# A change to a kernel

A Trainium2 kernel in raw Bass. Each change is traced through the code before it is run; then its result is given, and at the end why.

## The inputs

From the reference program:

~~~python
D_MODEL = 2048
BATCH = 1
SEQ = 256
DEPTH = 1
POOL_WIDTH = D_MODEL // 2
POOL_WINDOWS = (2, 4, 8, 16)
N_POOL_GROUPS = len(POOL_WINDOWS)
POOL_GROUP = POOL_WIDTH // N_POOL_GROUPS
N_Q_HEADS = 16
N_KV_HEADS = 4
GROUP = N_Q_HEADS // N_KV_HEADS
HEAD_DIM = D_MODEL // N_Q_HEADS
NSA_WIDTH = N_Q_HEADS * HEAD_DIM
KV_WIDTH = N_KV_HEADS * HEAD_DIM
CMP_BLOCK = 32
CMP_STRIDE = 16
CMP_HIDDEN = 2 * HEAD_DIM
SEL_BLOCK = 64
N_SEL = 16
WINDOW = 512
Q_BLOCK = 128
ROPE_THETA = 10000.0
EPS = 1e-6
NEG = -1e30
FORCE = 1e6
N_BRANCHES = 2
IN_SPLITS = (POOL_WIDTH, POOL_WIDTH, NSA_WIDTH, KV_WIDTH, KV_WIDTH, KV_WIDTH, KV_WIDTH,
             KV_WIDTH, KV_WIDTH, NSA_WIDTH, 3 * N_Q_HEADS)
D_IN = sum(IN_SPLITS)
CHUNK = 64
N_MEM = 256
N_BRANCH = 3
D_CONV = D_MODEL // 2
CONV_WIDTH = 31
ATTN_HEAD_DIM = 64
D_ATTN = D_MODEL // 2
N_ATTN_HEADS = D_ATTN // ATTN_HEAD_DIM
LEFT_CHUNKS = 8
BAND = LEFT_CHUNKS + 1
MAX_REL = 256
N_MEM_HEADS = 4
D_MEM = D_MODEL // 2
def setup_inputs(seed=0):
    out = dict(first_inputs(seed))
    for name, value in second_inputs(seed + 1).items():
        if name != "x":
            out[name + "_2"] = value
    return out
def setup_inputs(seed=0):
    import zlib
    import numpy as np
    out = dict(_drawn_inputs(seed))
    spreads = {}
    factors = {'cmp_pe_k': 8.0,
     'cmp_w1_k': 2.922,
     'cmp_w2_k': 2.794,
     'cmp_pe_v': 6.514,
     'b_merge': 8.0,
     'mem_norm_g_2': 8.0,
     'gate_b_2': 4.125,
     'conv_b_2': 14.578,
     'conv_ln_b_2': 29.385,
     'rel_bias_2': 25.253,
     'ffn_conv_b_2': 11.954,
     'conv_ln_g_2': 8.0,
     'ffn_norm_g_2': 4.615}
    for name, (base, spread) in spreads.items():
        noise = np.random.default_rng([zlib.crc32(name.encode()), seed]).standard_normal(out[name].shape)
        drawn = base * np.exp(spread * noise) if base else spread * noise
        out[name] = __import__('jax').numpy.asarray(drawn.astype(out[name].dtype))
    for name, factor in factors.items():
        out[name] = (out[name] * factor).astype(out[name].dtype)
    return out
~~~

## The kernel

This version passes the check below. Parts that the changes do not touch are left out, as marked.

~~~python
from contextlib import ExitStack
import numpy as np
import concourse.bass as bass
from concourse import mybir
F32 = mybir.dt.float32
F32R = mybir.dt.float32r
ALU = mybir.AluOpType
ACT = mybir.ActivationFunctionType
AX = mybir.AxisListType
P = 128
T = 256
D = 2048
KD = D // P
POOL_WIDTH = 1024
HEADS, KV_HEADS, HEAD_DIM = 16, 4, 128
# ... lines 16 to 21 stand in the diff
D_CONV, CONV_WIDTH = 1024, 31
D_ATTN, A_HEADS, A_DIM, CHUNK, MAX_REL = 1024, 16, 64, 64, 256
N_MEM, M_HEADS, M_DIM = 256, 4, 256
D_FF = 5632
FFN_TAPS = 3
UNIT = 256
TILE_K = 8
C_UPOOL = 0
C_GPOOL = C_UPOOL + POOL_WIDTH
C_Q = C_GPOOL + POOL_WIDTH
C_KC = C_Q + D
C_VC = C_KC + KV_WIDTH
C_KS = C_VC + KV_WIDTH
C_VS = C_KS + KV_WIDTH
C_KW = C_VS + KV_WIDTH
C_VW = C_KW + KV_WIDTH
C_GNSA = C_VW + KV_WIDTH
C_GBR = C_GNSA + D
# ... lines 40 to 55 left out
CONSTS = [("ident", P), ("ones", P), ("eps", 1), ("pad", 7), ("cos", T), ("sin", T), ("cos_c", 16), ("sin_c", 16),
          ("mask1", 512), ("mask0", 288), ("rowvalid", 2), ("rcnt", 64)]
# ... lines 58 to 62 left out
def shape_constants():
    c = np.zeros((P, NCONST), np.float32)
    def put(name, v):
        at, n = CONST_AT[name]
        c[:v.shape[0], at:at + v.shape[1]] = v
    half = HEAD_DIM // 2
# ... lines 69 to 74 left out
    put("ident", np.eye(P, dtype=np.float32))
# ... lines 76 to 79 left out
    co, si = tables(np.arange(16) * CMP_STRIDE + CMP_BLOCK - 1)
# ... lines 81 to 86 left out
    def cmp_mask(q0):
        n = np.arange(16)[None, :]
        ok = (n * CMP_STRIDE + CMP_BLOCK - 1 <= q0 + q) & (n < N_CMP)
        return np.where(ok, 0.0, NEG).astype(np.float32)
    put("mask0", np.concatenate([causal, causal, cmp_mask(0), cmp_mask(P)], 1))
    put("rowvalid", np.concatenate([q >= CMP_BLOCK - 1, q + P >= CMP_BLOCK - 1], 1).astype(np.float32))
    r = np.zeros((P, 4, 16), np.float32)
    for g, w in enumerate((2, 4, 8, 16)):
        r[:, g, :] = 1.0 / np.minimum(np.arange(16) + 1, w)
    put("rcnt", r.reshape(P, 64))
    put("eps", np.full((P, 1), EPS, np.float32))
    return c
class Queue:
    def __init__(self, sem):
        self.sem, self.count, self.steps, self.seen = sem, 0, [], {}
    def wait(self, *tokens):
        for sem, value in tokens:
            if value > self.seen.get(sem.name, 0):
                self.seen[sem.name] = value
                self.steps.append((sem, value))
    def run(self, fn, *tokens):
        self.wait(*tokens)
        self.count += 1
        self.steps.append(lambda e: fn(e).then_inc(self.sem, 1))
        return self.sem, self.count
    def dma(self, out, in_, sem_count, *tokens):
        self.wait(*tokens)
        sem_count[1] += 16
        sem = sem_count[0]
        self.steps.append(lambda e: e.dma_start(out, in_).then_inc(sem, 16))
# ... lines 117 to 123 left out
def two_blocks(nc, A, out):
    with ExitStack() as ctx:
# ... lines 126 to 133 left out
        def at(name, kb, shape, dt=F32):
            names[0] += 1
            size = 4 * int(np.prod(shape[1:]))
            assert kb * KB + size <= ARENA, (name, kb, size)
            return nc.alloc_sbuf_tensor_at(f"{name}_{names[0]}", shape, dt, offset=base + int(kb * KB)).ap()
        RAW, HI, LO = 3, 3, 3
        raw = [at("w_raw", 8 * i, [P, TILE_K * UNIT]) for i in range(RAW)]
        w_hi = [at("w_hi", 24 + 8 * i, [P, TILE_K * UNIT], F32R) for i in range(HI)]
        w_lo = [at("w_lo", 48 + 8 * i, [P, TILE_K * UNIT], F32R) for i in range(LO)]
        RB, RA, RC, RD, RX = 72, 104, 136, 152, 168
# ... lines 144 to 150 left out
        def const(name, p0=0, p1=P):
            a, n = CONST_AT[name]
            return consts[p0:p1, a:a + n]
        ident, ones = const("ident"), const("ones")
        banks = [ctx.enter_context(nc.psum_tensor(f"bank{i}", [P, 512], F32)) for i in range(8)]
        main = banks[:3]
        SA, SB, TA, TB, OB = banks[3:8]
        d_vec, d_const = [sem("d_vec"), 0], [sem("d_const"), 0]
        d_x = [[sem(f"d_x{i}"), 0] for i in range(2)]
        t_vec = act.dma(vecs, A["vecs"], d_vec)
        t_const = act.dma(consts, A["consts"], d_const)
# ... lines 162 to 164 left out
        hl_free = [None] * HI
        ready = []
        loaded = []
        def load_tile():
            i = len(loaded)
            src = tiles[i]
            nk, n = src.shape[1], src.shape[2]
            dst = raw[i % RAW][:, 0:nk * n].rearrange("p (k n) -> p k n", n=n)
            loaded.append((dst, sp.dma(dst, src, d_raw[i % RAW], *raw_free[i % RAW])))
        def split_tile():
            i = len(ready)
            while len(loaded) < min(i + RAW, len(tiles)):
                load_tile()
            src, t_load = loaded[i]
            nk, n = src.shape[1], src.shape[2]
            hi = w_hi[i % HI][:, 0:nk * n].rearrange("p (k n) -> p k n", n=n)
            lo = w_lo[i % LO][:, 0:nk * n].rearrange("p (k n) -> p k n", n=n)
            free = [hl_free[i % HI]] if hl_free[i % HI] else []
            t_hi = act.run(lambda e: e.activation(hi, src, ACT.Copy), t_load, *free)
            t_lo = dve.run(lambda e: e.tensor_tensor(lo, src, hi.bitcast(F32), ALU.subtract), t_hi, t_load, *free)
            raw_free[i % RAW] = [t_hi, t_lo]
            ready.append((hi, lo, t_hi, t_lo))
            if len(loaded) < len(tiles):
                load_tile()
        class Split:
            def __init__(self, name, kb_hi, kb_lo, nk, n=T):
                self.hi = at(name + "_hi", kb_hi, [P, nk, n], F32R)
                self.lo = at(name + "_lo", kb_lo, [P, nk, n], F32R)
                self.made = [None] * nk
            def make(self, k0, k1, src, *tokens):
                hi, lo = self.hi[:, k0:k1, :], self.lo[:, k0:k1, :]
                t_hi = act.run(lambda e: e.activation(hi, src, ACT.Copy), *tokens)
                t_lo = dve.run(lambda e: e.tensor_tensor(lo, src, hi.bitcast(F32), ALU.subtract), t_hi, *tokens)
                for k in range(k0, k1):
                    self.made[k] = (t_hi, t_lo)
                return t_hi, t_lo
        bank_free = {}
        def take(bank):
            return bank_free.get(bank.name, ())
        def give(bank, *tokens):
            bank_free[bank.name] = tokens
        def products(hi, lo, kk, moving, k, dst, cols, first):
            def fn(e):
                a = moving.hi[:, k, :]
                e.matmul(dst, hi[:, kk, cols], a, start=first, stop=True, skip_group_check=True)
                e.matmul(dst, hi[:, kk, cols], moving.lo[:, k, :], start=False, stop=True, skip_group_check=True)
                return e.matmul(dst, lo[:, kk, cols], a, start=False, stop=True, skip_group_check=True)
            return fn
        def products_token(hi, lo, kk, moving, k, dst, tok, n, first):
            def fn(e):
                a = moving.hi[:, k, tok]
                e.matmul(dst, a, hi[:, kk, 0:n], start=first, stop=True, skip_group_check=True)
# ... lines 217 to 228 stand in the diff
                tiles.append(view[:, a:b, :])
            jobs.append(dict(parts=parts, n=n, moving=moving, evac=evac, kind=kind, before=before, after=after, k0=k0,
                             last_use=last_use))
        def advance():
            for g in list(side):
                try:
                    next(g)
                except StopIteration:
                    side.remove(g)
        def later(n, g):
            for _ in range(n):
                yield
            return (yield from g)
        def finish(*gens):
            while any(g in side for g in gens):
                advance()
        def spawn(g):
            side.append(g)
            return g
        def drive():
            at_tile = 0
            for j, job in enumerate(jobs):
# ... lines 251 to 257 stand in the diff
                    while len(ready) < min(at_tile + 1 + LOOK, len(tiles)):
                        split_tile()
# ... lines 260 to 266 stand in the diff
                            first = a == 0 and o == 0 and kk == 0
# ... lines 268 to 276 stand in the diff
                                tok = pe.run(f)
                            else:
                                pe.steps.append(f)
                    hl_free[at_tile % HI] = tok
                    at_tile += 1
                    if b < job["parts"][-1][1]:
                        advance()
                give(bank, *job["evac"](bank, tok))
                if job["after"]:
                    job["after"](tok)
                advance()
            while side:
                advance()
# ... lines 290 to 295 left out
        def column_sum(src, bank, *tokens):
            return pe.run(lambda e: e.matmul(bank[:, 0:T], ones, src, start=True, stop=True), t_const, *tokens, *take(bank))
        def inverse_std(t_sum, bank, n):
            eps = const("eps")
            t = act.run(lambda e: e.activation(rstd, bank[:, 0:T], ACT.Sqrt, bias=eps, scale=1.0 / n), t_sum, t_const, last(dve))
            give(bank, t)
            return dve.run(lambda e: e.reciprocal(rstd, rstd), t)
        def mean_square(src, tokens):
            for j in range(KD // 2):
# ... lines 305 to 309 left out
                if j == 0:
                    t = dve.run(lambda e, a=a, b=b: e.tensor_tensor(sumsq, a, b, ALU.add), t_sq, last(pe))
                else:
                    t = dve.run(lambda e, a=a: e.tensor_tensor(sumsq, sumsq, a, ALU.add), t_sq, t)
                    t = dve.run(lambda e, b=b: e.tensor_tensor(sumsq, sumsq, b, ALU.add), t)
# ... lines 315 to 317 left out
            t_sum = column_sum(sumsq, TB, t)
            yield
            return inverse_std(t_sum, TB, D)
        def rms_norm(src, tokens, gain, dst, split, *split_free):
            t_rstd = yield from mean_square(src, tokens)
            done = []
            for j in range(KD // 2):
                d = dst[:, 2 * j:2 * j + 2, :] if dst is not None else sq[j % 2]
                free = sq_read[j % 2] if dst is None else ()
# ... lines 327 to 329 left out
                if split is not None:
                    t_hl = split.make(2 * j, 2 * j + 2, d, t, *split_free)
                    if dst is None:
                        sq_read[j % 2] = t_hl
                done.append((t,))
                if j % 2:
                    yield
            return done
        xT, memT = A["x"], A["mem"]
        chunked = lambda ap: ap.rearrange("(k p) t -> p k t", p=P)
        x_sb = at("x", RC, [P, KD, T])
        h = Split("h", RA, RA + 16, KD)
        t_x = []
        for j in range(4):
            t_x += [[sp.dma(x_sb[:, 4 * j:4 * j + 4, :], chunked(xT)[:, 4 * j:4 * j + 4, :], [sem(f"d_xin{j}"), 0])]] * 2
        q1 = at("q", RB, [P, HEADS, T])
        k_sel = at("k_sel", RB + 16, [P, KV_HEADS, T])
        k_win = at("k_win", RB + 20, [P, KV_HEADS, T])
        v_sel = at("v_sel", RB + 24, [P, 2, KV_WIDTH])
# ... lines 349 to 355 stand in the diff
        kc_t = at("kc", FREE1 + 14.25, [P, KV_HEADS, 16])
        gate6 = at("gate6", FREE1 + 14.5, [P, HEADS, 6])
        hid = at("hid", FREE1 + 14.875, [P, 2, KV_HEADS * N_CMP])
        vc_t = at("vc", FREE1 + 15.375, [16, KV_HEADS, HEAD_DIM])
        tmp_free = [(), ()]
        t_half = []
        def halve_biases():
            for name in ("b_merge", "gate_b"):
                a, n = VEC_AT[name]
                v = vecs[:, a:a + n]
                t_half.append(dve.run(lambda e, v=v: e.tensor_scalar(v, v, 0.5, None, ALU.mult), t_vec))
        halve_biases()
        rope_turn = [0]
        def rope_to(dst, note):
            def evac(bank, tok):
                i = rope_turn[0] % 2
                rope_turn[0] += 1
                sw = evac_tmp[i]
                z = bank[:, :].rearrange("p (c t) -> p c t", c=2)
                cos = const("cos").unsqueeze(1).broadcast_to([P, 2, T])
                sin = const("sin").unsqueeze(1).broadcast_to([P, 2, T])
                act.run(lambda e: e.copy(sw[0:64, :, :], z[64:128, :, :]), tok, *tmp_free[i])
                t_sw = act.run(lambda e: e.copy(sw[64:128, :, :], z[0:64, :, :]))
                t0 = dve.run(lambda e: e.tensor_tensor(dst, z, cos, ALU.mult), tok, t_sw, t_const)
                t1 = dve.run(lambda e: e.tensor_tensor(sw, sw, sin, ALU.mult), t_sw)
                t2 = dve.run(lambda e: e.tensor_tensor(dst, dst, sw, ALU.add), t0, t1)
                tmp_free[i] = (t2,)
                note.append(t2)
                return t_sw, t0
            return evac
        def to_sbuf(dst, scale=1.0, note=None):
            def evac(bank, tok):
                src = bank[:, :].rearrange("p (c t) -> p c t", c=2)
                t = act.run(lambda e: e.activation(dst, src, ACT.Copy, scale=scale), tok)
                if note is not None:
                    note.append(t)
                return (t,)
            return evac
        g_h = spawn(rms_norm(x_sb, t_x, "norm_w", None, h))
        def first_norm():
# ... lines 396 to 400 left out
            finish(g_h)
        w_in = A["w_in"]
        rows = (0, D)
        n_raw = [[], []]
        for s, col in enumerate((C_KC, C_VC)):
            for u in range(2):
                unit(w_in, rows, col + u * UNIT, h, to_sbuf(raw_c[s][:, 2 * u:2 * u + 2, :], note=n_raw[s]),
                     before=first_norm if s == 0 and u == 0 else None,
# ... lines 409 to 411 left out
        cmp_out = {}
        def blocks(s):
            name = ("pe_k", "pe_v")[s]
            kb4 = kb.rearrange("p l (h n) -> p l h n", h=KV_HEADS)
            t_kb = []
            for l in range(CMP_BLOCK):
                src = raw_c[s][:, :, l:l + CMP_STRIDE * (N_CMP - 1) + 1:CMP_STRIDE]
                t = pool.run(lambda e, l=l, src=src: e.tensor_scalar(kb4[:, l, :, :], src, vec(name, l), None, ALU.add),
                             *n_raw[s], t_vec, *kb_free[0])
                if l % 8 == 7:
                    t_kb.append(t)
            yield
            while s == 1 and "cmp0" not in cmp_out:
                yield
            for i in range(4):
                yield
# ... lines 428 to 444 stand in the diff
            return evac
# ... lines 446 to 454 stand in the diff
                def mm(e):
                    for f in range(2):
                        m = e.matmul(ps, w2_sb[0][:, f, :], hid[:, f, :], start=f == 0, stop=f == 1)
                    return m
                t = pe.run(mm, cmp_out["hid0"], t_w2[0], *take(TA))
                cmp_out["hid_read"] = t
                z = ps.rearrange("p (h n) -> p h n", h=KV_HEADS)
                shape = [P, KV_HEADS, N_CMP]
                cos = const("cos_c")[:, 0:N_CMP].unsqueeze(1).broadcast_to(shape)
                sin = const("sin_c")[:, 0:N_CMP].unsqueeze(1).broadcast_to(shape)
                yield
                t_z = dve.run(lambda e: e.memset(kc_t, 0.0))
                act.run(lambda e: e.activation(kc_sw[0:64], z[64:128], ACT.Copy, scale=0.5), t)
                t_sw = act.run(lambda e: e.activation(kc_sw[64:128], z[0:64], ACT.Copy, scale=0.5))
                t0 = dve.run(lambda e: e.scalar_tensor_tensor(kc_raw2, z, 0.5, cos, ALU.mult, ALU.mult), t, t_sw, t_const)
                t1 = dve.run(lambda e: e.tensor_tensor(kc_sw, kc_sw, sin, ALU.mult), t_sw)
                t2 = dve.run(lambda e: e.tensor_tensor(kc_t[:, :, 0:N_CMP], kc_raw2, kc_sw, ALU.add), t0, t1, t_z)
                give(TA, t_sw, t0)
                cmp_out["kc"] = t2
            else:
                def mm(e):
                    for hh in range(KV_HEADS):
                        for f in range(2):
                            m = e.matmul(TA[0:N_CMP, hh * P:(hh + 1) * P], hid[:, f, hh * N_CMP:(hh + 1) * N_CMP],
                                         w2_sb[1][:, f, :], start=f == 0, stop=f == 1)
                    return m
                t = pe.run(mm, cmp_out["hid1"], t_w2[1], *take(TA))
                yield
                t = act.run(lambda e: e.activation(vc_t[0:N_CMP], TA[0:N_CMP, :].rearrange("p (h n) -> p h n", h=KV_HEADS),
                                                   ACT.Copy, scale=0.5), t)
                give(TA, t)
                cmp_out["vc"] = t
        def start_blocks(s):
            g_blocks[s] = spawn(blocks(s))
        for u in range(2):
            unit(w_in, rows, C_KS + u * UNIT, h, rope_to(k_sel[:, 2 * u:2 * u + 2, :], n_k))
        for u in range(2):
# ... lines 492 to 498 stand in the diff
            unit(w_in, rows, C_VS + u * UNIT, h, to_sbuf(v_sel[:, :, u * UNIT:(u + 1) * UNIT], note=n_k), kind="token")
# ... lines 500 to 520 stand in the diff
                cmp_unit(1)
            unit(w_in, rows, C_Q + u * UNIT, h, rope_to(q1[:, 2 * u:2 * u + 2, :], n_q),
                 after=(lambda tok: spawn(attention1())) if u == 7 else None)
        SC1 = HEAD_DIM ** -0.5
        s_free, head_done = [(), ()], [None] * HEADS
        pt_free = [()]
        def head1(hd):
            kv, b = hd // (HEADS // KV_HEADS), hd % 2
            S = s_buf[b]
            st = stats[:, 16 * b:16 * b + 16]
            mx, sm = st[:, 0:6], st[:, 6:12]
            q0_, q1_ = q1[:, hd, 0:P], q1[:, hd, P:T]
            def score(e):
# ... lines 534 to 539 left out
            t_s = pe.run(score, n_q[hd // 2], *n_k, cmp_out["kc"], *take(SA), *take(SB))
            yield
            t_a = dve.run(lambda e: e.scalar_tensor_tensor(S[:, 0:512], SA[:, :], SC1, const("mask1"), ALU.mult, ALU.add),
                          t_s, *s_free[b])
            t_b = dve.run(lambda e: e.scalar_tensor_tensor(S[:, 512:800], SB[:, 0:288], SC1, const("mask0"), ALU.mult, ALU.add))
            give(SA, t_a)
            give(SB, t_b)
# ... lines 547 to 552 left out
            for i, (o, n) in enumerate(segs):
# ... lines 554 to 557 left out
            t = dve.run(lambda e: e.tensor_tensor(sm, sm, gate6[:, hd, :], ALU.mult), t, cmp_out["gates"])
            for i, m, n in groups:
                v = S[:, segs[i][0]:segs[i][0] + m * n].rearrange("p (m n) -> p m n", m=m)
                c = sm[:, i:i + m].unsqueeze(2).broadcast_to([P, m, n])
                t_p = dve.run(lambda e, v=v, c=c: e.tensor_tensor(v, v, c, ALU.mult), t)
            yield
            def flip(e):
                e.transpose(TA[:, 0:P], S[:, 512:640], ident)
                e.transpose(TA[:, P:2 * P], S[:, 0:P], ident)
                e.transpose(TA[:, 2 * P:3 * P], S[:, 640:768], ident)
                e.transpose(TA[:, 3 * P:4 * P], S[:, 256:384], ident)
                e.transpose(TB[:, 0:P], S[:, P:2 * P], ident)
                e.transpose(TB[:, P:2 * P], S[:, 384:512], ident)
                e.transpose(TB[0:16, 2 * P:3 * P], S[:, 768:784], ident)
                return e.transpose(TB[0:16, 3 * P:4 * P], S[:, 784:800], ident)
            t_t = pe.run(flip, t_p, *take(TA), *take(TB))
            s_free[b] = (t_t,)
            yield
            pt = pt_buf
            t0 = act.run(lambda e: e.copy(pt[:, 0:512], TA[:, :]), t_t, *pt_free[0])
            t1 = dve.run(lambda e: e.tensor_copy(pt[:, 512:768], TB[:, 0:256]), t_t, *pt_free[0])
            t2 = dve.run(lambda e: e.tensor_copy(pt[0:16, 768:1024], TB[0:16, 256:512]))
            give(TA, t0)
            give(TB, t1, t2)
            yield
            def values(e):
                c = slice(kv * P, (kv + 1) * P)
                e.matmul(OB[:, 0:T], v_sel[:, 0, c], pt[:, 0:256], start=True, stop=False, skip_group_check=True)
                e.matmul(OB[:, 0:T], v_win[:, 0, c], pt[:, 256:512], start=False, stop=False, skip_group_check=True)
                e.matmul(OB[:, 0:T], vc_t[0:N_CMP, kv, :], pt[0:N_CMP, 768:1024], start=False, stop=False, skip_group_check=True)
                e.matmul(OB[:, P:T], v_sel[:, 1, c], pt[:, 512:640], start=False, stop=False, skip_group_check=True)
                return e.matmul(OB[:, P:T], v_win[:, 1, c], pt[:, 640:768], start=False, stop=True, skip_group_check=True)
            t_v = pe.run(values, t0, t1, t2, *n_k, cmp_out["vc"], *take(OB))
            pt_free[0] = (t_v,)
            yield
            t_o = act.run(lambda e: e.copy(q1[:, hd, :], OB[:, 0:T]), t_v)
            give(OB, t_o)
            head_done[hd] = t_o
        def attention1():
            for hd in range(HEADS):
                g = spawn(head1(hd))
# ... lines 599 to 605 left out
        pooled = Split("pooled", FREE1 + 23.375, FREE1 + 25.375, 2)
        ypool = Split("ypool", RD, RD + 8, 8)
        pool_free = {"pu": (), "pp": (), "split": ()}
        n_pg = []
        def gpool_evac(j):
            def evac(bank, tok):
                th = evac_tmp[j % 2]
                z = bank[:, :].rearrange("p (c t) -> p c t", c=2)
                t = act.run(lambda e: e.activation(th, z, ACT.Tanh, scale=0.5), tok, *tmp_free[j % 2])
                t = dve.run(lambda e: e.scalar_tensor_tensor(pgate[:, 2 * j:2 * j + 2, :], th, 1.0, z, ALU.add, ALU.mult),
                            t, *kb_free[0], last(pool))
                tmp_free[j % 2] = (t,)
                n_pg.append(t)
                return (t,)
            return evac
        def upool_evac(g):
            def evac(bank, tok):
                w = 2 << g
                z = bank[:, :].rearrange("p (c t) -> p c t", c=2)
                t_u = act.run(lambda e: e.copy(pu, z), tok, *pool_free["pu"], cmp_out["vc"])
                src, t_prev = pu, t_u
                free = pool_free["pp"]
                for i in range(g + 1):
                    d = 1 << i
                    dst = pp[i % 2]
                    t0 = dve.run(lambda e, s=src, o=dst, d=d: e.tensor_tensor(o[:, :, d:], s[:, :, d:], s[:, :, :T - d], ALU.add),
                                 t_prev, *free)
                    t_prev = dve.run(lambda e, s=src, o=dst, d=d: e.tensor_copy(o[:, :, 0:d], s[:, :, 0:d]), t_prev, t0)
                    src = dst
                rc = const("rcnt")[:, 16 * g:16 * g + 16].unsqueeze(1).broadcast_to([P, 2, 16])
                ta = dve.run(lambda e, s=src: e.tensor_tensor(s[:, :, 0:16], s[:, :, 0:16], rc, ALU.mult), t_prev, t_const)
# ... lines 637 to 644 left out
        def mix_evac(g):
            def evac(bank, tok):
# ... lines 647 to 653 left out
                t_hl = ypool.make(2 * g, 2 * g + 2, y, t, *kb_free[0], cmp_out["kb_read"])
# ... lines 655 to 657 left out
        for j in range(4):
            unit(w_in, rows, C_GPOOL + j * UNIT, h, gpool_evac(j))
            if j >= 1:
                unit(A["pool_mix"][j - 1], (0, UNIT), 0, pooled, mix_evac(j - 1))
            unit(w_in, rows, C_UPOOL + j * UNIT, h, upool_evac(j),
                 before=(lambda: cmp_out.__setitem__("kb_read", last(pe))) if j == 0 else None)
        ma = at("merged_a", RC, [P, KD, T])
        gm1 = at("gate_b1", RD, [P, KD, T])
        gate_t = {}
        n_ma, n_gm1 = [], []
        def gate0_evac(c):
            def evac(bank, tok):
                th = evac_tmp[c % 2]
                for i in range(2):
                    t = act.run(lambda e, i=i: e.activation(th[:, i, :], bank[:, i * T:(i + 1) * T], ACT.Tanh,
                                                            bias=vec("b_merge", 2 * c + i), scale=0.5), tok, *t_half, *tmp_free[c % 2])
# ... lines 674 to 676 left out
        def ya_evac(c):
            def evac(bank, tok):
                th = evac_tmp[c % 2]
                z = bank[:, :].rearrange("p (c t) -> p c t", c=2)
                t = dve.run(lambda e: e.scalar_tensor_tensor(ma[:, 2 * c:2 * c + 2, :], th, 1.0, z, ALU.add, ALU.mult),
                            tok, gate_t[c], *ypool.made[7])
                tmp_free[c % 2] = (t,)
                n_ma.append(t)
                return (t,)
            return evac
        def ya_unit(c):
            unit(A["w_pool_out"], (0, POOL_WIDTH), c * UNIT, ypool, ya_evac(c),
# ... lines 689 to 708 left out
        def gnsa_evac(c):
            def evac(bank, tok):
                th = evac_tmp[c % 2]
# ... lines 712 to 714 left out
                t_z = dve.run(lambda e: e.scalar_tensor_tensor(th, th, 1.0, z, ALU.add, ALU.mult), t)
# ... lines 716 to 729 left out
        for c in range(8):
            unit(w_in, rows, C_GNSA + c * UNIT, h, gnsa_evac(c), before=wait_heads(c),
# ... lines 732 to 736 left out
        def yb_evac(c):
            def evac(bank, tok):
                m = mtmp[c % 2]
                z = bank[:, :].rearrange("p (c t) -> p c t", c=2)
                t_z = dve.run(lambda e: e.scalar_tensor_tensor(m, gm1[:, 2 * c:2 * c + 2, :], 1.0, z, ALU.add, ALU.mult),
# ... lines 742 to 821 left out
        def g_evac(j):
            def evac(bank, tok):
                th = e2[j % 2]
# ... lines 825 to 835 left out
        def conv():
# ... lines 837 to 876 left out
            for g in range(2):
                t_g = dve.run(lambda e, g=g: e.tensor_tensor(cy[:, 4 * g:4 * g + 4, :], cy[:, 4 * g:4 * g + 4, :], r, ALU.mult), t)
            yield
            for j in range(4):
                th = e2[j % 2]
                for c in range(2):
                    k = 2 * j + c
                    t = act.run(lambda e, k=k: e.activation(cy[:, k, :], cy[:, k, :], ACT.Identity, bias=vec("ln_b", k),
                                                            scale=vec("ln_g", k)), t_g)
# ... lines 886 to 927 left out
        def head2(hd):
# ... lines 929 to 937 left out
            def score(e):
                kk = slice(r, r + 64)
# ... lines 940 to 960 left out
            t_t = pe.run(flip, t_p, *take(TA))
# ... lines 962 to 982 left out
        def gate_evac2(br, c):
            def evac(bank, tok):
                th = gtmp[c % 2]
# ... lines 986 to 992 left out
        def y_evac2(br, c):
            def evac(bank, tok):
                th = gtmp[c % 2]
# ... lines 996 to 998 left out
                if br == 0:
                    t_z = t = dve.run(lambda e: e.scalar_tensor_tensor(m, th, 1.0, z, ALU.add, ALU.mult), tok, tg, *b2["glu_read"])
                else:
                    t_z = dve.run(lambda e: e.scalar_tensor_tensor(th, th, 1.0, z, ALU.add, ALU.mult), tok, tg)
# ... lines 1003 to 1031 left out
        def headm(m):
# ... lines 1033 to 1057 left out
            def flip(e):
                for kt in range(2):
                    for qt in range(2):
                        x = e.transpose(TA[:, kt * T + qt * P:kt * T + (qt + 1) * P], S[:, qt * T + kt * P:qt * T + (kt + 1) * P], ident)
                return x
            t_t = pe.run(flip, t_p, *take(TA))
            s2_free[0] = (t_t,)
            t = act.run(lambda e: e.copy(pt, TA[:, :]), t_t, *pt2_free[0])
            give(TA, t)
# ... lines 1067 to 1073 left out
            t_v = pe.run(values, t, *n_km[4:8], *take(OB))
            pt2_free[0] = (t_v,)
            v = OB[:, :].rearrange("p (c t) -> p c t", c=2)
            t_o = act.run(lambda e: e.copy(qm[:, c0:c0 + 2, :], v), t_v)
            give(OB, t_o)
# ... lines 1079 to 1082 left out
        def split_ao(tok):
            for c in range(4):
                ao.make(2 * c, 2 * c + 2, q2[:, 2 * c:2 * c + 2, :], head2_done[4 * c + 1], head2_done[4 * c + 3], b2["yc_read"])
            g_memh.append(spawn(mem_heads()))
        g_memh = []
        for u in range(4):
            unit(w_in2, rows, C2_QM + u * UNIT, xn, qm_evac(u), before=heads2_done if u == 0 else None,
                 after=split_ao if u == 3 else None)
        branch(1, A["w_attn_out"], ao, None, None)
        def mem_ready():
            finish(g_memh[0])
        def split_m2(tok):
            for c in range(8):
                m2_split.make(2 * c, 2 * c + 2, m2[:, 2 * c:2 * c + 2, :], n_m2["m", 2, c], tok)
            b2["m2_split"] = m2_split.made[15]
        branch(2, A["w_mem_out"], mo, mem_ready, split_m2)
        hres = at("h_res", RD, [P, KD, T])
# ... lines 1100 to 1107 left out
        def wo_evac(c):
            def evac(bank, tok):
                z = bank[:, :].rearrange("p (c t) -> p c t", c=2)
                t = dve.run(lambda e: e.scalar_tensor_tensor(hres[:, 2 * c:2 * c + 2, :], z, 0.5, x2r[c % 2], ALU.mult, ALU.add),
                            tok, t_x2r[c], *b2["m2_split"])
                n_h.append(t)
                h_tokens.append((t,))
                return (t,)
            return evac
        hn = Split("hn", RB, RB + 16, KD)
        g_ffn = [None]
        def after_wo(c):
            def f(tok):
                if c == 0:
                    g_ffn[0] = spawn(rms_norm(hres, h_tokens, "ffn_norm", None, hn, tok))
                b2["a_free"] = tok
            return f
        for c in range(8):
            unit(A["w_o"], rows, c * UNIT, m2_split, wo_evac(c), before=load_x2(c), after=after_wo(c))
        HALF = D_FF // 2
        HK = HALF // P
        gated = Split("gated", RA, RA + 22, HK)
# ... lines 1130 to 1135 left out
        def conv3(dst, bank, tok, k0, *free):
            w = lambda i, tap: vec("ffn_w", (k0 + i) * FFN_TAPS + tap)
            z = lambda i, n: bank[:, i * T:i * T + n]
            for i in range(2):
                t = act.run(lambda e, i=i: e.activation(dst[:, i, :], z(i, T), ACT.Identity, bias=vec("ffn_b", k0 + i),
                                                        scale=w(i, 2)), tok, *free)
            last_t = [t, t]
            for back in (1, 2):
                for i in range(2):
                    last_t[i] = dve.run(lambda e, i=i, b=back: e.scalar_tensor_tensor(
                        dst[:, i, b:], z(i, T - b), w(i, 2 - b), dst[:, i, b:], ALU.mult, ALU.add), last_t[i])
# ... lines 1147 to 1153 left out
        def gate_evac(half, j):
            def evac(bank, tok):
                b = j % 2
                done = conv3(fg[b], bank, tok, D_FF // P + half * HK + 2 * j, *f_free[b], b2["wo_x2"])
                t = act.run(lambda e: e.activation(ft[b], fg[b], ACT.Tanh, scale=0.5), *done, *f_free[b])
                t = dve.run(lambda e: e.scalar_tensor_tensor(fg[b], ft[b], 1.0, fg[b], ALU.add, ALU.mult), t)
# ... lines 1160 to 1163 left out
        def down_evac(half, c):
            def evac(bank, tok):
                z = bank[:, :].rearrange("p (c t) -> p c t", c=2)
                m = hres[:, 2 * c:2 * c + 2, :]
                t = dve.run(lambda e: e.scalar_tensor_tensor(m, z, 0.5, m, ALU.mult, ALU.add), tok, n_h[c],
                            *([hn.made[15][1]] if half == 0 else []))
# ... lines 1170 to 1172 left out
        def ffn_start():
            finish(g_ffn[0])
            b2["wo_x2"] = n_h[7]
            gated_free[0] = b2["a_free"]
        for half in range(2):
            for j in range(HALF // UNIT):
                unit(A["w_up"], rows, half * HALF + j * UNIT, hn, val_evac(half, j),
                     before=ffn_start if half == 0 and j == 0 else None)
                unit(A["w_up"], rows, D_FF + half * HALF + j * UNIT, hn, gate_evac(half, j))
            for c in range(8):
                unit(A["w_down"], (half * HALF, (half + 1) * HALF), c * UNIT, gated, down_evac(half, c),
# ... lines 1184 to 1188 left out
        finish(spawn(last_norm()))
# ... lines 1190 to 1193 left out
        sp.wait(t_out)
        sp.wait(*b2["x2"])
# ... lines 1196 to 1211 left out
def kernel(**inputs):
    import concourse.bacc as bacc
    from concourse.bass_utils import run_bass_kernel_spmd as run
    def layer(name):
        return np.ascontiguousarray(np.asarray(inputs[name])[0])
    def chunks(v):
        return v.reshape(-1, P).T
    def taps(w):
        return w.reshape(w.shape[0], -1, P).transpose(2, 1, 0).reshape(P, -1)
    parts = {
        "norm_w": chunks(layer("norm_w")), "pool_scale": chunks(layer("pool_scale")),
        "b_merge": chunks(layer("b_merge")), "final_norm_w": chunks(np.asarray(inputs["final_norm_w"])),
        "pe_k": layer("cmp_pe_k").T, "pe_v": layer("cmp_pe_v").T,
        "mix_norm": chunks(layer("mix_norm_g_2")), "mem_norm": chunks(layer("mem_norm_g_2")),
        "gate_b": chunks(layer("gate_b_2")), "conv_w": taps(layer("conv_w_2")), "conv_b": chunks(layer("conv_b_2")),
        "ln_g": chunks(layer("conv_ln_g_2")), "ln_b": chunks(layer("conv_ln_b_2")),
        "ffn_norm": chunks(layer("ffn_norm_g_2")), "ffn_w": taps(layer("ffn_conv_w_2")),
        "ffn_b": chunks(layer("ffn_conv_b_2")), "final_norm_2": chunks(np.asarray(inputs["final_norm_g_2"])),
    }
# ... lines 1231 to 1240 stand in the diff
        "w_mem_kv": layer("w_mem_kv_2"), "w_mem_out": layer("w_mem_out_2"), "w_o": layer("w_o_2"),
        "w_up": layer("w_up_2"), "w_down": layer("w_down_2"),
    }
    arrays = {k: np.ascontiguousarray(v) for k, v in arrays.items()}
    nc = bacc.Bacc("TRN2", target_bir_lowering=False, num_devices=1)
    aps = {k: nc.dram_tensor(k, v.shape, F32, kind="ExternalInput").ap() for k, v in arrays.items()}
    out = nc.dram_tensor("out", (D, T), F32, kind="ExternalOutput").ap()
    two_blocks(nc, aps, out)
    got = run(nc, [arrays], core_ids=[0]).results[0]["out"]
    return np.ascontiguousarray(got.T)[None]
~~~

## The check

Each version is built for the chip and then run in the instruction-level simulator with its race detector on. The run must end, and the outputs must be finite and agree with the reference within bounds. A version can fail by a data race, a semaphore race, a deadlock, NaN or inf, wrong values, a read of memory that it has not written, or a refusal by the build. The simulator fills memory that was never written with NaN and refuses most reads of bytes that still belong to an earlier tile.

## Change 1, to the kernel above

~~~diff
--- before.py
+++ after.py
@@ -16,6 +16,7 @@
 KV_WIDTH = KV_HEADS * HEAD_DIM
 CMP_BLOCK, CMP_STRIDE = 32, 16
 N_CMP = (T - CMP_BLOCK) // CMP_STRIDE + 1
+N_BLOCKS = KV_HEADS * N_CMP
 N_GATES = 3 * HEADS
 EPS = 1e-6
 NEG = -1e30
@@ -217,12 +218,30 @@
                 e.matmul(dst, a, lo[:, kk, 0:n], start=False, stop=True, skip_group_check=True)
                 return e.matmul(dst, moving.lo[:, k, tok], hi[:, kk, 0:n], start=False, stop=True, skip_group_check=True)
             return fn
+        def products_blocks(hi, lo, kk, moving, k, dst, first):
+            def fn(e):
+                a = slice(k * N_BLOCKS, k * N_BLOCKS + P)
+                e.matmul(dst, moving.flat_hi[:, a], hi[:, kk, :], start=first, stop=True, skip_group_check=True)
+                e.matmul(dst, moving.flat_hi[:, a], lo[:, kk, :], start=False, stop=True, skip_group_check=True)
+                return e.matmul(dst, moving.flat_lo[:, a], hi[:, kk, :], start=False, stop=True, skip_group_check=True)
+            return fn
+        def products_narrow(slot, kk, moving, k, dst, first):
+            def fn(e):
+                a = slice(kk * N_GATES, kk * N_GATES + P)
+                hi, lo, x = w_hi[slot % HI], w_lo[slot % LO], moving.hi[:, k, :]
+                e.matmul(dst, hi[:, a], x, start=first, stop=True, skip_group_check=True)
+                e.matmul(dst, hi[:, a], moving.lo[:, k, :], start=False, stop=True, skip_group_check=True)
+                return e.matmul(dst, lo[:, a], x, start=False, stop=True, skip_group_check=True)
+            return fn
         jobs = []
         side = []
         LOOK = 2
         def unit(w, rows, col, moving, evac, kind="channel", n=UNIT, before=None, after=None, k0=0, last_use=None):
             nk = (rows[1] - rows[0]) // P
-            view = w[rows[0]:rows[1], col:col + n].rearrange("(k p) n -> p k n", p=P)
+            if kind == "narrow":
+                view = w.rearrange("p (k n) -> p k n", n=n)
+            else:
+                view = w[rows[0]:rows[1], col:col + n].rearrange("(k p) n -> p k n", p=P)
             step = TILE_K if n == UNIT else nk
             parts = [(k, min(k + step, nk)) for k in range(0, nk, step)]
             for a, b in parts:
@@ -251,7 +270,6 @@
                 if job["before"]:
                     job["before"]()
                 bank = main[j % 3]
-                cover = job["kind"] == "cmp"
                 n = job["n"]
                 tok = None
                 for a, b in job["parts"]:
@@ -260,7 +278,7 @@
                     hi, lo, t_hi, t_lo = ready[at_tile]
                     pe.wait(t_hi, t_lo, *(take(bank) if a == 0 else ()))
                     mv = job["moving"]
-                    outer = range(n // P) if job["kind"] != "token" else range(T // P)
+                    outer = range(1) if job["kind"] in ("blocks", "narrow") else range(2)
                     for o in outer:
                         for kk in range(b - a):
                             k = job["k0"] + a + kk
@@ -268,9 +286,11 @@
                             pe.wait(*mv.made[k])
                             if job["kind"] == "channel":
                                 f = products(hi, lo, kk, mv, k, bank[:, o * T:(o + 1) * T], slice(o * P, (o + 1) * P), first)
-                            elif job["kind"] == "cmp":
-                                f = products(hi, lo, kk, mv, k, bank[:, o * 64:o * 64 + KV_HEADS * N_CMP],
-                                             slice(o * P, (o + 1) * P), first)
+                            elif job["kind"] == "blocks":
+                                pe.wait(*mv.made[min(k + 2, CMP_BLOCK - 1)])
+                                f = products_blocks(hi, lo, kk, mv, k, bank[:, 0:T], first)
+                            elif job["kind"] == "narrow":
+                                f = products_narrow(at_tile, kk, mv, k, bank[:, 0:T], first)
                             else:
                                 f = products_token(hi, lo, kk, mv, k, bank[:, o * T:o * T + n], slice(o * P, (o + 1) * P), n, first)
                             if o == outer[-1] and kk == b - a - 1:
@@ -349,7 +369,10 @@
         v_win = at("v_win", RB + 28, [P, 2, KV_WIDTH])
         raw_c = [at("kc_raw", RC, [P, KV_HEADS, T]), at("vc_raw", RC + 4, [P, KV_HEADS, T])]
         kb = at("kb", RC + 8, [P, CMP_BLOCK, KV_HEADS * N_CMP])
-        kb_split = Split("kb", RD, RD + 8, CMP_BLOCK, KV_HEADS * N_CMP)
+        kb_split = Split("kb", RD, RD + 8, CMP_BLOCK, N_BLOCKS)
+        pad_from = CMP_BLOCK * N_BLOCKS
+        kb_split.flat_hi = at("kb_flat_hi", RD, [P, pad_from + P - N_BLOCKS], F32R)
+        kb_split.flat_lo = at("kb_flat_lo", RD + 8, [P, pad_from + P - N_BLOCKS], F32R)
         evac_tmp = [at("evac_tmp", FREE1 + 2 * i, [P, 2, T]) for i in range(2)]
         s_buf = [at("scores", FREE1 + 4 + 3.125 * i, [P, 800]) for i in range(2)]
         pt_buf = at("pT", FREE1 + 10.25, [P, 1024])
@@ -428,17 +451,18 @@
                 kb_free[0] = kb_split.make(8 * i, 8 * i + 8, kb[:, 8 * i:8 * i + 8, :], t_kb[i],
                                            *([cmp_out["cmp0"]] if s else []))
                 yield
+        pool.run(lambda e: e.memset(kb_split.flat_hi[:, pad_from:].bitcast(F32), 0.0))
+        t_pad = pool.run(lambda e: e.memset(kb_split.flat_lo[:, pad_from:].bitcast(F32), 0.0))
         g_blocks = [None, None]
         def cmp_evac(s):
             def evac(bank, tok):
-                z = bank[:, 0:128].rearrange("p (c n) -> p c n", c=2)[:, :, 0:KV_HEADS * N_CMP]
-                th = evac_tmp[0][:, :, 0:KV_HEADS * N_CMP]
-                t = act.run(lambda e: e.activation(th, z, ACT.Tanh, scale=0.5), tok, *tmp_free[0],
-                            *((cmp_out["hid_read"],) if s else ()))
-                t = dve.run(lambda e: e.scalar_tensor_tensor(hid, th, 1.0, z, ALU.add, ALU.mult), t,
-                            *((cmp_out["hid_read"],) if s else ()))
+                z = bank[0:N_BLOCKS, 0:T]
+                th = evac_tmp[0][0:N_BLOCKS, 0, :]
+                t = act.run(lambda e: e.activation(th, z, ACT.Tanh, scale=0.5), tok, *tmp_free[0])
+                t = dve.run(lambda e: e.scalar_tensor_tensor(hid_rows, th, 1.0, z, ALU.add, ALU.mult), t,
+                            *((cmp_out["rows_read"],) if s else ()))
                 tmp_free[0] = (t,)
-                cmp_out["hid%d" % s] = t
+                cmp_out["rows%d" % s] = t
                 cmp_out["cmp%d" % s] = tok
                 spawn(second_layer(s))
                 return (t,)
@@ -446,9 +470,22 @@
         w2_sb = [at("w2k", 190, [P, 2, HEAD_DIM]), at("w2v", 191, [P, 2, HEAD_DIM])]
         t_w2 = [act.dma(w2_sb[s], A["cmp_w2_" + "kv"[s]].rearrange("(k p) n -> p k n", p=P), [sem("d_w2" + "kv"[s]), 0])
                 for s in range(2)]
+        hid_rows = at("hid_rows", 192.5, [N_BLOCKS, T])
         kc_raw2 = at("kc2", 192, [P, KV_HEADS, N_CMP])
         kc_sw = at("kcsw", 192.25, [P, KV_HEADS, N_CMP])
         def second_layer(s):
+            yield
+            def turn(e):
+                for f in range(2):
+                    m = e.transpose(TA[:, f * 64:f * 64 + N_BLOCKS], hid_rows[:, f * P:(f + 1) * P],
+                                    ident[0:N_BLOCKS, 0:N_BLOCKS])
+                return m
+            t = pe.run(turn, cmp_out["rows%d" % s], t_const, *take(TA))
+            cmp_out["rows_read"] = t
+            v = TA[:, 0:128].rearrange("p (f n) -> p f n", f=2)[:, :, 0:N_BLOCKS]
+            t = act.run(lambda e: e.copy(hid, v), t, *((cmp_out["hid_read"],) if s else ()))
+            give(TA, t)
+            cmp_out["hid%d" % s] = t
             yield
             if s == 0:
                 ps = TA[:, 0:KV_HEADS * N_CMP]
@@ -492,7 +529,7 @@
             unit(w_in, rows, C_KW + u * UNIT, h, rope_to(k_win[:, 2 * u:2 * u + 2, :], n_k))
         def cmp_unit(s):
             w = A["cmp_w1_" + "kv"[s]].rearrange("l d f -> (l d) f")
-            unit(w, (0, CMP_BLOCK * HEAD_DIM), 0, kb_split, cmp_evac(s), kind="cmp", before=lambda: finish(g_blocks[s]))
+            unit(w, (0, CMP_BLOCK * HEAD_DIM), 0, kb_split, cmp_evac(s), kind="blocks", before=lambda: (finish(g_blocks[s]), pe.wait(t_pad)))
         cmp_unit(0)
         jobs[-1]["after"] = lambda tok: start_blocks(1)
         for u in range(2):
@@ -500,21 +537,32 @@
         for u in range(2):
             unit(w_in, rows, C_VW + u * UNIT, h, to_sbuf(v_win[:, :, u * UNIT:(u + 1) * UNIT], note=n_k), kind="token")
         def gates_evac(bank, tok):
-            z = bank[:, :].rearrange("p (c t) -> p c t", c=2)[:, :, 0:N_GATES]
-            th = evac_tmp[1][:, :, 0:N_GATES]
-            t = act.run(lambda e: e.activation(th, z, ACT.Tanh, scale=0.5), tok, *tmp_free[1])
-            t = dve.run(lambda e: e.tensor_scalar(th, th, 0.5, 0.5, ALU.mult, ALU.add), t)
-            g = th.rearrange("p c (h b) -> p c h b", b=3)
-            for i, (qt, br) in enumerate(((1, 1), (1, 2), (0, 1), (0, 2))):
-                dve.run(lambda e, i=i, qt=qt, br=br: e.tensor_copy(gate6[:, :, i], g[:, qt, :, br]), t)
-            rv = const("rowvalid")
-            for i in range(2):
-                t_g = dve.run(lambda e, i=i: e.tensor_scalar(gate6[:, :, 4 + i], g[:, i, :, 0], rv[:, i:i + 1], None, ALU.mult),
-                              t, t_const)
-            tmp_free[1] = (t_g,)
-            cmp_out["gates"] = t_g
-            return (t_g,)
-        unit(w_in, rows, C_GBR, h, gates_evac, kind="token", n=N_GATES)
+            th = evac_tmp[1][0:N_GATES, 0, :]
+            t_z = act.run(lambda e: e.activation(th, bank[0:N_GATES, 0:T], ACT.Tanh, scale=0.5), tok, *tmp_free[1])
+            t = dve.run(lambda e: e.tensor_scalar(th, th, 0.5, 0.5, ALU.mult, ALU.add), t_z)
+            tmp_free[1] = (t,)
+            def turn(e):
+                for qt in range(2):
+                    m = e.transpose(TB[:, qt * 64:qt * 64 + N_GATES], th[:, qt * P:(qt + 1) * P], ident[0:N_GATES, 0:N_GATES])
+                return m
+            def place():
+                yield
+                t_t = pe.run(turn, t, t_const, *take(TB))
+                yield
+                g = lambda qt, br: TB[:, qt * 64:qt * 64 + N_GATES].rearrange("p (h b) -> p h b", b=3)[:, :, br]
+                for i, (qt, br) in enumerate(((1, 1), (1, 2), (0, 1), (0, 2))):
+                    dve.run(lambda e, i=i, v=g(qt, br): e.tensor_copy(gate6[:, :, i], v), t_t)
+                rv = const("rowvalid")
+                for i in range(2):
+                    t_g = dve.run(lambda e, i=i, v=g(i, 0): e.tensor_scalar(gate6[:, :, 4 + i], v, rv[:, i:i + 1], None, ALU.mult))
+                give(TB, t_g)
+                cmp_out["gates"] = t_g
+                tmp_free[1] = (*tmp_free[1], t_t)
+            tmp_free[1] = (t,)
+            g_place.append(spawn(place()))
+            return (t_z,)
+        g_place = []
+        unit(A["w_gates"], rows, 0, h, gates_evac, kind="narrow", n=N_GATES)
         n_q = []
         for u in range(8):
             if u == 1:
@@ -1231,10 +1279,11 @@
     windows = np.lib.stride_tricks.sliding_window_view(layer("rel_bias_2")[:, ::-1], T, axis=1)
     rows_q = windows[:, MAX_REL - np.arange(T), :]
     rel = np.concatenate([rows_q[:, P:, :], rows_q[:, :P, :P]], axis=2)
+    w_gates = layer("w_in")[:, C_GBR:].reshape(KD, P, N_GATES).transpose(1, 0, 2).reshape(P, KD * N_GATES)
     arrays = {
         "vecs": np.concatenate([parts[name] for name, _ in VECS], axis=1), "consts": shape_constants(),
         "x": layer("x").T, "mem": layer("mem_2").T, "rel_bias": rel,
-        "w_in": layer("w_in"), "pool_mix": layer("pool_mix"), "cmp_w1_k": layer("cmp_w1_k"), "cmp_w2_k": layer("cmp_w2_k"),
+        "w_in": layer("w_in"), "w_gates": w_gates, "pool_mix": layer("pool_mix"), "cmp_w1_k": layer("cmp_w1_k"), "cmp_w2_k": layer("cmp_w2_k"),
         "cmp_w1_v": layer("cmp_w1_v"), "cmp_w2_v": layer("cmp_w2_v"), "w_pool_out": layer("w_pool_out"),
         "w_nsa_out": layer("w_nsa_out"), "w_merge": layer("w_merge"), "w_out": layer("w_out"),
         "w_in_2": layer("w_in_2"), "w_conv_out": layer("w_conv_out_2"), "w_attn_out": layer("w_attn_out_2"),
~~~

### Trace

1. Hunks in order.
- `N_BLOCKS` = 4 × 15 = 60, with `N_CMP` = (256−32)//16+1 = 15.
- `products_blocks`: stationary is a 128-column window of `flat_hi`/`flat_lo`. `products_narrow`: stationary is a 128-column window of the whole slot `w_hi[slot % HI]`/`w_lo[slot % LO]`.
- `unit`: kind "narrow" views `w` as [128, 16, 48].
- `cover` is removed.
- `outer` is `range(1)` for blocks and narrow, else `range(2)`.
- Dispatch: new kinds write `bank[:, 0:T]`; blocks adds a wait on `made[min(k+2, 31)]`.
- `flat_hi` at RD and `flat_lo` at RD+8, new tensors over the bytes of `kb_split.hi`/`.lo`.
- Two Pool memsets of the pad, token `t_pad`; `cmp_evac` writes `hid_rows`.
- `hid_rows` at 192.5 KB; `second_layer` transposes into TA and copies to `hid`.
- `cmp_unit` uses "blocks" and waits on `t_pad`.
- `gates_evac` transposes through TB in the generator `place`.
- Host array `w_gates` [128, 768].

2. `outer`. Channel jobs had `range(n // P)`; every printed channel unit has n = 256, giving 2. Token jobs had `T // P` = 2. Both match `range(2)`.

3. Space. Flat length is `pad_from + P - N_BLOCKS` = 1920 + 68 = 1988 elements, 7952 bytes, under the 8192 between RD and RD+8. `flat_lo` ends at 160 KB + 7952 bytes, below RX = 168 KB. `kcsw` takes 240 bytes from 192.25 KB and stops short of 192.5 KB. `hid_rows` takes 1024 bytes, 192.5 to 193.5 KB. `ARENA` and `FREE1` are in left-out lines, so neither the assert nor an overlap with later tensors can be summed.

4. Blocks windows. k=0 reads columns 0:128, which are chunks 0, 1 and 8 columns of chunk 2. k=15 reads 900:1028, chunks 15 to 17. k=31 reads 1860:1988, chunk 31 plus the pad 1920:1988. The waits `made[k]` and `made[min(k+2, 31)]` cover the spanned groups, since `make` works in groups of 8. The pad memsets use disjoint byte ranges; `t_pad` is the second one's count on Pool's semaphore, and `pe.wait(t_pad)` precedes the job. Output rows 0:60 hold the real product; only `bank[0:N_BLOCKS, 0:T]` is evacuated.

5. Who writes `kb_flat_hi[:, 0:1920]` under that name? `at` calls `alloc_sbuf_tensor_at` afresh, so `kb_flat_hi` is a separate tensor from `kb_hi`. `make` writes `self.hi[:, k0:k1, :]`, that is `kb_hi`. Under the flat names only the pad memsets write. The first `products_blocks` matmul reads `flat_hi[:, 0:128]`, bytes last written as `kb_hi`. The check refuses most reads of bytes that belong to an earlier tile. Whether it applies that rule to hand-placed tensors at one offset is not stated, so this is a possible stale read and is held open.

6. Narrow tile loading. n = 48 ≠ UNIT, so `step = nk` = 16 and there is one part (0, 16). `split_tile` writes `w_hi[i % HI][:, 0:nk * n]`, columns 0:768, and the same for `w_lo`. The windows are kk=0: 0:128; kk=7: 336:464; kk=13: 624:752; kk=14: 672:800; kk=15: 720:848. The last two read 32 and 80 columns past 768.

7. Were columns 768:848 written? Count tiles: 4 KC/VC units × 2 parts = 8; KS 4; KW 4; `cmp_unit(0)` 4096/128 = 32 chunks, 4 parts; VS 4; VW 4. The gate tile is index 28, slot 1. Tile 25 used slot 1 and wrote columns 0:2048 under the same tensor name. ACT's write of tile 28 waits on `hl_free[1]`, the PE token of tile 25's job, which waited for tile 25's `t_hi`, `t_lo`. So the read is of written, ordered bytes. The next writer, tile 31, waits on `hl_free[1]` = the narrow job's `tok`. The extra columns only feed output rows 48:128, which `bank[0:N_GATES, 0:T]` skips. This closes.

8. Narrow values. `w_gates[p, k*48 + g]` = `w_in[k*128 + p, C_GBR + g]`; D_IN − C_GBR = 48 matches. Row g of the bank is gate g over 256 tokens. After `turn`, `TB[:, qt*64 + g]` is gate g for token qt·128 + p, and `(h b)` with b = 3 gives the old layout. `TB` reads are single PSUM inputs, the two `tensor_scalar` ones with an SBUF pointer scalar, legal on VectorE.

9. Guard on `th` = `evac_tmp[1]` after `gates_evac`. It sets `tmp_free[1] = (t,)`, the DVE scaling only. `t_t`, the PE transposes that read `th`, joins `tmp_free[1]` at the end of `place`. Call the gates job J. Its evac spawns `place`; the `advance()` after the evac runs `place` to its first `yield`. Job J+1 is Q unit u=0 with parts (0,8), (8,16). After part 0, b = 8 < 16, so `advance()` queues `turn` on PE and yields. After part 1, b = 16, no advance. Then `job["evac"]` runs `rope_to`'s evac while `place` is still unfinished.

10. Which buffer does that evac take? `rope_turn` counts 2 KS and 2 KW evacs, so it is 4 and i = 0. It writes `evac_tmp[0]` and waits on `tmp_free[0]`, not touching `th`. The following `advance()` finishes `place`: `tmp_free[1] = (t, t_t)`. Job J+2 is `cmp_unit(1)`, using `evac_tmp[0]`. Job J+3, Q u=1, has i = 1 and waits on `(t, t_t)` before its copy into `sw`. The suspicion of step 9 closes, and `cmp_out["gates"]` is set long before `attention1`.

11. `second_layer`. The transposes read `hid_rows` [60 × 128] with `ident[0:60, 0:60]` into `TA[:, f*64:f*64+60]`, fp32, after `rows%d` and `take(TA)`. The copy into `hid` waits on the transposes and, for s=1, on `hid_read`; that wait moved from the evac to the new writer of `hid`. `give(TA, t)` precedes the second-layer matmul, which waits on `hid0`. For s=1 the write of `hid_rows` waits on `rows_read`. For s=0 the generator needs four advances; the VS, VW and gate jobs supply them well before `cmp_unit(1)`.

12. PSUM flags. Each blocks job writes one region `bank[:, 0:T]` with `first` only on its first matmul, so one group per bank. The Trainium skill, "PSUM — Partial Sum Buffer", says a start clears the written-bits of the whole bank on the quadrants that the matmul writes; here no second group shares it. TB's earlier readers are covered by `take(TB)`.

13. Pad against later users of RD. `ypool.hi` at RD overwrites the pad later, after `kb_read` = `last(pe)`, which follows the PE wait on `t_pad`. For s=1, `make` waits on `cmp0`, the token of all blocks matmuls of s=0, including window reads. The memset output is a float32 view of a float32r tensor read by a float32r matmul; the Trainium skill does not say whether the build objects.

14. Weighing. Semaphore order, indices and values close in steps 4 and 6 to 13. The one access left open is step 5: every blocks matmul reads data bytes through `kb_flat_hi`/`kb_flat_lo`, while those bytes are written only as `kb_hi`/`kb_lo`. It is met on every schedule at the first matmul of `cmp_unit(0)`. A build refusal over the arena or the float32r memset would come earlier but rests on nothing printed. The forecast is a refused read of another tensor's bytes, with a pass the next likeliest outcome if aliased hand-placed tensors are treated as plain bytes.

Verdict before the run: it reads memory that it has not written, or goes out of bounds (chance of passing: 42 in 100).

### Result

The version read memory that it had not written, or went out of bounds.

~~~text
RuntimeError: Attempt to read data for sbuf tensor kb_flat_hi_30_78 (id: 36) accessed memory that's potentially conflicting with
  - kb_hi_28_76 (line 139, 
~~~

## Trying a fix

Step 5 found it: kb_flat_hi (id 36) is the window tensor that products_blocks reads, and kb_hi is the one make writes. The message is cut after line 139. kb_flat_lo carries the same slip. One tensor per half must own the chunks and the pad.

~~~diff
--- before.py
+++ after.py
@@ -370,8 +370,10 @@
         raw_c = [at("kc_raw", RC, [P, KV_HEADS, T]), at("vc_raw", RC + 4, [P, KV_HEADS, T])]
         kb = at("kb", RC + 8, [P, CMP_BLOCK, KV_HEADS * N_CMP])
-        kb_split = Split("kb", RD, RD + 8, CMP_BLOCK, N_BLOCKS)
         pad_from = CMP_BLOCK * N_BLOCKS
-        kb_split.flat_hi = at("kb_flat_hi", RD, [P, pad_from + P - N_BLOCKS], F32R)
-        kb_split.flat_lo = at("kb_flat_lo", RD + 8, [P, pad_from + P - N_BLOCKS], F32R)
+        kb_split = Split("kb", RD, RD + 8, 1, pad_from + P - N_BLOCKS)
+        kb_split.flat_hi, kb_split.flat_lo = kb_split.hi[:, 0, :], kb_split.lo[:, 0, :]
+        kb_split.hi = kb_split.flat_hi[:, 0:pad_from].rearrange("p (l n) -> p l n", n=N_BLOCKS)
+        kb_split.lo = kb_split.flat_lo[:, 0:pad_from].rearrange("p (l n) -> p l n", n=N_BLOCKS)
+        kb_split.made = [None] * CMP_BLOCK
         evac_tmp = [at("evac_tmp", FREE1 + 2 * i, [P, 2, T]) for i in range(2)]
         s_buf = [at("scores", FREE1 + 4 + 3.125 * i, [P, 800]) for i in range(2)]
~~~

Each half is now one tensor of 1988 columns: make writes chunks through a view of columns 0:1920, the memsets fill the rest, and every window reads the same tensor. Space is unchanged at 7952 bytes per half, and made again has 32 entries. The remaining risk is a fault hidden behind the first matmul: the early pad memset against a left-out tensor, or hid_rows against a later one. The printed waits make a pass likely. Chance of passing: 83 in 100.

The patched version passed the check.

The pass confirms that one owner per half satisfies the check, and that nothing hidden behind the first refusal fails it: the pad memsets, `hid_rows` and the narrow job ran through. The patch quiets the check: addresses, layout, instructions and waits stay as they were; no chip run of the patched version is shown. It takes back no part of the change.

## Why change 1 failed

The rule that decides the case is the check's own, and the message confirms it for hand-placed tensors: for most reads, the bytes must be last written under the tensor that reads them, and each `at` call makes a new tensor. Before the change, `products` read `moving.hi`, the tensor that `make` wrote.

By the code, only the checker objects: both names cover the same addresses in the same layout (60 columns per chunk), and `pe.wait` on `made[k]`, `made[min(k + 2, CMP_BLOCK - 1)]` and `t_pad` orders the writes before the reads. No chip run of this version is shown.

The trace in hindsight. The forecast was right, and step 5 decided it. The result settles that step's open doubt: the check applies its rule to hand-placed tensors at one offset. The failing run got past the build, so the arena assert of step 3 held and the float32 memset view of step 13 was accepted. Step 3 left its sum open because `ARENA` and `FREE1` stand in left-out lines; step 7's tile count assumed that the left-out lines add no unit. The failing run stopped before the narrow job; the patched version ran that job with its lines unchanged and passed, which agrees with steps 6 to 10.

To carry over. When a change adds a second hand-placed tensor over an existing one, check that the bytes read through it were last written under that same tensor; semaphore order alone does not satisfy the simulator, while a view cut from one allocation does.
